# A change to a kernel

A Trainium2 kernel in raw Bass. Each change is traced through the code before it is run; then its result is given, and at the end why.

## The inputs

From the reference program:

~~~python
D_MODEL = 1024
BATCH = 1
SEQ = 512
DEPTH = 2
SSM_GROUP = 16
N_GROUPS = D_MODEL // SSM_GROUP
SSM_STATE = 64
N_HEADS = 16
HEAD_DIM = D_MODEL // N_HEADS
ATTN_DIM = N_HEADS * HEAD_DIM
D_FF = 4 * D_MODEL
Q_BLOCK = 128
N_A_LAYERS = DEPTH // 2
N_B_LAYERS = DEPTH - N_A_LAYERS
RMS_EPS = 1e-6
DT_MIN = 1e-3
DT_MAX = 1e-1
DEPTH_2 = 1
MEM_LEN = 256
DIFF_HEADS = 8
DIFF_HEAD_DIM = 64
DIFF_V_DIM = 2 * DIFF_HEAD_DIM
DIFF_QK_WIDTH = DIFF_HEADS * 2 * DIFF_HEAD_DIM
DIFF_WIDTH = DIFF_HEADS * DIFF_V_DIM
CONV_WIDTH = D_MODEL
CONV_K = 3
MEM_HEADS = 4
MEM_HEAD_DIM = 256
MEM_WIDTH = MEM_HEADS * MEM_HEAD_DIM
N_BRANCH = 3
D_FF_2 = 4 * D_MODEL
NORM_EPS = 1e-6
MASK_VALUE = -1e30
SPLIT_SIZES = (DIFF_QK_WIDTH, DIFF_QK_WIDTH, DIFF_WIDTH, 3 * CONV_WIDTH, MEM_WIDTH, N_BRANCH * D_MODEL)
SPLIT_POINTS = tuple(int(v) for v in np.cumsum(SPLIT_SIZES)[:-1])
PROJ_WIDTH = int(sum(SPLIT_SIZES))
_drawn_inputs = setup_inputs
def setup_inputs(seed=0):
    out = dict(first_inputs(seed))
    for name, value in second_inputs(seed + 1).items():
        if name != "x":
            out[name + "_2"] = value
    return out
def setup_inputs(seed=0):
    import zlib
    import numpy as np
    out = dict(_drawn_inputs(seed))
    spreads = {}
    factors = {'ssm_a_re': 64.0,
     'norm_mem_g_2': 8.0,
     'q_norm_g_2': 6.577,
     'k_norm_g_2': 6.163,
     'lam_k1_2': 2.997,
     'lam_q2_2': 24.141,
     'lam_k2_2': 64.0,
     'subln_g_2': 11.855,
     'mq_norm_g_2': 8.0,
     'mk_norm_g_2': 8.0,
     'norm_mlp_g_2': 3.802}
    for name, (base, spread) in spreads.items():
        noise = np.random.default_rng([zlib.crc32(name.encode()), seed]).standard_normal(out[name].shape)
        drawn = base * np.exp(spread * noise) if base else spread * noise
        out[name] = __import__('jax').numpy.asarray(drawn.astype(out[name].dtype))
    for name, factor in factors.items():
        out[name] = (out[name] * factor).astype(out[name].dtype)
    return out
~~~

## The kernel

This version passes the check below. Parts that the changes do not touch are left out, as marked.

~~~python
import math
from contextlib import ExitStack, contextmanager
import numpy as np
import concourse.bass as bass
from concourse import mybir
F32 = mybir.dt.float32
F32R = mybir.dt.float32r
ACT = mybir.ActivationFunctionType
ALU = mybir.AluOpType
AX = mybir.AxisListType
P = 128
D = 1024
L = 512
KC = D // P
TB = L // P
DFF = 4 * D
# ... lines 17 to 29 left out
HD = 64
DH = 8
MH = 4
ML = 256
MB = ML // P
STAGES = [("glu", 16)]
# ... lines 36 to 43 left out
FIRST, COUNT, NSLAB = {}, dict(STAGES), 0
for _n, _c in STAGES:
    FIRST[_n] = NSLAB
# ... lines 47 to 54 left out
class Slab:
    def __init__(self, at, idx, it, body):
        self.at, self.idx, self.it, self.body = at, idx, it, body
    def done(self, d=0):
        n = self.at + d + 1
        return n if self.it is None else self.it * self.body + n
    def raw_full(self, d=0):
        n = 16 * ((self.at + d) // RAW + 1)
        return n if self.it is None else self.it * (16 * self.body // RAW) + n
    def chunk(self, per=1):
        n = self.idx // per
        return n if self.it is None else self.it * (self.body // per) + n
class Counts:
    def __init__(self):
        self.n, self.it, self.per = {}, None, {}
    def up(self, sem, by=1):
        self.n[sem] = self.n.get(sem, 0) + by
        return self.now(sem)
    def now(self, sem, d=0):
        n = self.n.get(sem, 0) + d
        return n if self.it is None or not self.per.get(sem) else self.it * self.per[sem] + n
def loop(eng, cnt, times, per):
    before = {s: cnt.n.get(s, 0) for s in per}
    with eng.Fori(0, times) as it:
        cnt.it, cnt.per = it, per
        yield it
        cnt.it, cnt.per = None, {}
        for s, k in per.items():
            assert cnt.n.get(s, 0) - before[s] == k, (s, cnt.n.get(s, 0) - before[s], k)
            cnt.n[s] = before[s] + k * times
def slabs(eng, cnt, name, per, body=4, peel=0):
    first, count = FIRST[name], COUNT[name]
    if first + count == NSLAB:
        peel = count // body
    for s in range(peel * body):
        yield Slab(first + s, s, None, 0)
    turns = count // body - peel
    if count % body or turns < 2:
        for s in range(peel * body, count):
            yield Slab(first + s, s, None, 0)
        return
    for it in loop(eng, cnt, turns, per):
        for s in range(body):
            yield Slab(first + peel * body + s, peel * body + s, it, body)
def two_blocks(nc, a):
    ctx = ExitStack()
    base = 16512
    KB = 1024
    def at(name, off, shape, dt=F32):
        return nc.alloc_sbuf_tensor_at(name, [P] + list(shape), dt, offset=base + off)
    R = at("resid", 0, [KC, L])
# ... lines 106 to 108 left out
    M = at("merged", 48 * KB, [KC, L])
    P1, P2, P3, P4 = (64 + 32 * i for i in range(4))
    XH, XL = at("x_hi", P1 * KB, [KC, L], F32R), at("x_lo", (P1 + 16) * KB, [KC, L], F32R)
    AH, AL = at("a_hi", P2 * KB, [KC, L], F32R), at("a_lo", (P2 + 16) * KB, [KC, L], F32R)
    QH, QL = at("q_hi", P3 * KB, [KC, L], F32R), at("q_lo", (P3 + 16) * KB, [KC, L], F32R)
    KH, KL = at("k_hi", P4 * KB, [KC, L], F32R), at("k_lo", (P4 + 16) * KB, [KC, L], F32R)
    VH2, VL2 = at("v2_hi", P2 * KB, [TB, D], F32R), at("v2_lo", (P2 + 16) * KB, [TB, D], F32R)
    NE = TB * (TB + 1) // 2 * P
    FKH, FKL = at("fox_kh", P4 * KB, [2, L], F32R), at("fox_kl", (P4 + 4) * KB, [2, L], F32R)
# ... lines 118 to 120 left out
    FQ, FK = at("fox_fq", 48 * KB, [HEADS // 4, L], F32R), at("fox_fk", 56 * KB, [HEADS // 4, L], F32R)
    FNH, FNL = at("f_nh", (P3 + 8) * KB, [L], F32R), at("f_nl", (P3 + 10) * KB, [L], F32R)
    FPH, FPL = at("f_ph", (P3 + 12) * KB, [L], F32R), at("f_pl", (P3 + 14) * KB, [L], F32R)
    FZ, FS, FT, ONES16 = (at(n, (P3 + 24 + 2 * i) * KB, [L]) for i, n in enumerate(("f_z", "f_s", "f_t", "f_one")))
# ... lines 125 to 130 stand in the diff
    M_PH, M_PL = at("mem_ph", (P2 + 16) * KB, [MB, L], F32R), at("mem_pl", (P2 + 20) * KB, [MB, L], F32R)
    MKH, MKL = at("mk_hi", P4 * KB, [KC, ML], F32R), at("mk_lo", (P4 + 8) * KB, [KC, ML], F32R)
    MVH, MVL = at("mv_hi", (P4 + 16) * KB, [MB, D], F32R), at("mv_lo", (P4 + 24) * KB, [MB, D], F32R)
    so = 48 * KB
# ... lines 135 to 142 left out
    S = ss("ssm_s", G * NK * 4, [G, NK])
# ... lines 144 to 170 left out
    RB = sm("rms", [L])
    T, T2, SQ, ACC, PSQ = (sm(n, [L]) for n in ("t", "t2", "sq", "acc", "psq"))
    VAL = at("val", (P2 + 28) * KB, [L])
    ident = sm("ident", [P])
    onesd = sm("ones", [P])
    bo64 = sm("ones64", [P])
# ... lines 177 to 193 left out
    with ctx:
        LIN = [pb("lin0"), pb("lin1")]
# ... lines 196 to 200 left out
        def sem(name):
            return ctx.enter_context(nc.semaphore(name))
        s_raw = [sem(f"raw_full{i}") for i in range(RAW)]
        s_hi, s_lo = sem("w_hi_done"), sem("w_lo_done")
        s_used, s_evac = sem("slab_used"), sem("slab_evac")
        s_x, s_hid = sem("x_ready"), sem("hid_ready")
        s_t, s_h = sem("t_ready"), sem("h_ready")
        s_step, s_astep, s_pstep = sem("dve_step"), sem("act_step"), sem("pool_step")
        s_in = [sem(f"in{i}") for i in range(7)]
        s_out = sem("out_written")
        s_ss, s_ms, s_v, s_rt = sem("sumsq_ready"), sem("meansq_ready"), sem("var_ready"), sem("root_ready")
        s_sig, s_sq, s_tp = sem("sig_ready"), sem("square_ready"), sem("transposed")
        s_const = sem("consts_ready")
        s_rows, s_frow = sem("f_rows"), sem("f_ready")
        s_sc, s_mx, s_e, s_p = sem("scores_done"), sem("max_ready"), sem("exp_ready"), sem("probs_ready")
        s_ph, s_pl, s_o, s_oh = sem("probs_hi"), sem("probs_lo"), sem("attn_out"), sem("attn_hi")
        s_tab, s_b0, s_dk, s_cl, s_wt, s_wtt, s_wi = (sem(n) for n in ("tables_ready", "b0_ready", "d_diag_ready", "cl_ready", "wt_ready", "wt_transposed", "wi_ready"))
        s_k, s_kp, s_vk, s_vr, s_yk, s_yr = (sem(n) for n in ("kernels_done", "kp_ready", "inflow_done", "inflow_read", "within_done", "within_read"))
        s_mt = [sem(f"mt_full{i}") for i in range(2)]
        s_u, s_usq, s_ug, s_usum = (sem(n) for n in ("u_ready", "u_squares", "u_gain", "u_sum"))
        s_state, s_y2, s_z = (sem(n) for n in ("states_ready", "y2_done", "z_ready"))
        s_zd, s_zb = ([sem(f"{n}{i}") for i in range(ZP)] for n in ("z_dram", "zb_full"))
# ... lines 223 to 228 stand in the diff
        block = ctx.enter_context(nc.Block())
        def done(*stages):
            return STOP in stages
        @block.sync
        def _(sp):
# ... lines 234 to 246 left out
            with sp.Fori(1, turns) as it:
                for s in range(RAW):
                    sp.wait_ge(s_lo, it * RAW + (s + 1 - RAW))
# ... lines 250 to 253 left out
            if STOP is None:
                for n in range(KC):
                    sp.wait_ge(s_evac, NSLAB - KC + n + 1)
                    sp.dma_start(a["out"][:, n, :], R[:, n, :]).then_inc(s_out, 16)
                sp.wait_ge(s_out, 16 * KC)
            else:
                sp.wait_ge(s_xdone, 1)
                src = {"mrg1": M, "mrg2": M, "mrg3": M}.get(STOP, R)
                sp.dma_start(a["out"], src[:]).then_inc(s_out, 16)
                sp.wait_ge(s_out, 16)
# ... lines 264 to 278 stand in the diff
                    nc.tensor.matmul(out, WH[:, b, w], xh[:, k, 0:cols], start=(k == 0), stop=False)
                    nc.tensor.matmul(out, WH[:, b, w], xl[:, k, 0:cols], start=False, stop=False)
                    last = nc.tensor.matmul(out, WL[:, b, w], xh[:, k, 0:cols], start=False, stop=(k == KC - 1))
                last.then_inc(s_used, 1)
# ... lines 283 to 291 stand in the diff
                for b in range(h * BATCHES // 2, (h + 1) * BATCHES // 2):
                    last = nc.tensor.matmul(AUX[:], bo16, Y[:, b * GB:(b + 1) * GB, :].rearrange("p g k -> p (g k)"),
                                            start=(b == 0), stop=(b == BATCHES - 1))
# ... lines 295 to 312 left out
            pe.sem_inc(s_wtt, 1)
# ... lines 314 to 344 left out
            for b in range(BATCHES):
# ... lines 346 to 351 left out
                                            CL[:, g, 1:CH + 1, :].rearrange("p j c -> p (j c)"),
                                            S[:, g, :], start=True, stop=True)
# ... lines 354 to 372 stand in the diff
                c.up(s_hid, KC * QUARTERS)
            mlp("mlp1")
            if done("mlp1"): return
            def to_keys(name, xh, xl, cols=L, blocks=TB):
# ... lines 377 to 382 left out
                for sl in slabs(pe, c, name, {s_x: 4}, peel=1):
                    def mid():
                        pe.wait_ge(s_evac, sl.done(-1))
                        turn((T, T2)[(sl.idx + 1) % 2], c.now(s_x, -1))
                    linear(sl, xh, xl, cols, mid if before else None)
                    before = sl
# ... lines 389 to 397 stand in the diff
                for qb in (q for bank in BANKS for q in bank):
                    n = (qb + 1) * P
# ... lines 400 to 420 left out
            def causal_values(out, vh, vl, ph, pl, cols):
                for kb in range(TB):
# ... lines 423 to 425 left out
                    dst = out[:, kb * P:L]
# ... lines 427 to 429 left out
                last.then_inc(s_o, 1)
# ... lines 431 to 443 left out
            X0 = c.now(s_x)
            SPLITS = 5
# ... lines 446 to 449 left out
            pe.wait_ge(s_x, X0 + 2)
# ... lines 451 to 453 left out
            for pair in range(HEADS // 2):
# ... lines 455 to 472 left out
                if more:
                    pe.wait_ge(s_x, x + 3)
                    fox_scores(2 * pair + 2)
# ... lines 476 to 498 stand in the diff
            pe.wait_ge(s_x, c.now(s_x))
            def dif_scores(h, comp):
                causal_scores(QH[:, h, :], QL[:, h, :], KH[:, h, :], KL[:, h, :], slice(HD * comp, HD * comp + HD), None)
# ... lines 502 to 504 left out
            for h in range(DH):
# ... lines 506 to 514 left out
                if h + 1 < DH:
                    pe.wait_ge(s_e, c.up(s_e, TB))
# ... lines 517 to 535 stand in the diff
            head_norm("mem_q", onesd, XH, XL, L, 2)
            pe.wait_ge(s_x, c.up(s_x, KC))
# ... lines 538 to 548 left out
            for h in range(MH):
# ... lines 550 to 560 left out
                if h >= 1:
                    pe.wait_ge(s_x, c.now(s_x, 2 * h))
                for j in range(2):
                    cols = slice((2 * h + j) * P, (2 * h + j + 1) * P)
                    for kb in range(MB):
                        nc.tensor.matmul((LIN[0], TR[2])[j][:], MVH[:, kb, cols], M_PH[:, kb, :], start=(kb == 0), stop=False)
# ... lines 567 to 577 stand in the diff
            c = Counts()
            def split_hi(sl):
                if sl.at + 2 >= NSLAB: return
                b, r = (sl.at + 2) % 2, (sl.at + 2) % RAW
                act.wait_ge(s_raw[r], sl.raw_full(2))
                if sl.at >= 0:
                    act.wait_ge(s_used, sl.done())
                nc.scalar.activation(WH[:, b, :], raw[:, r, :], ACT.Copy).then_inc(s_hi, 1)
            def f32(ap):
                return ap.bitcast(F32)
            def hi(dst, src, scale=1.0):
                nc.scalar.activation(dst, src, ACT.Copy, scale=scale).then_inc(s_h, 1)
            def root(y, ms, per=D, ready=s_ms):
                act.wait_ge(ready, c.up(ready))
                nc.scalar.activation(y, ms, ACT.Abs_reciprocal_sqrt, bias=epsc[:, PERS.index(per):PERS.index(per) + 1]).then_inc(s_rt, 1)
            act.dma_start(T2[:, 0:5 * G], a["ssm_s"]).then_inc(s_in[0], 16)
            for dst, name in ((Bre, "b_re"), (Bim, "b_im")):
                act.dma_start(dst[:], a[name]).then_inc(s_in[5], 16)
            for dst, name in ((Cre, "c_re"), (Cim, "c_im")):
                act.dma_start(dst[:], a[name]).then_inc(s_in[4], 16)
# ... lines 598 to 607 left out
            for h in range(2):
                g = slice(h * G // 2, (h + 1) * G // 2)
                nc.scalar.activation(Y[:, g, :], U[:, g, :], ACT.Square).then_inc(s_usq, 1)
# ... lines 611 to 668 left out
            def row(t, n):
                return t[:, bass.ds(n, 1), :].rearrange("p a t -> p (a t)") if not isinstance(n, int) else t[:, n, :]
            def gain(name, n):
                v = vec[name]
                return v[:, bass.ds(n, 1)] if not isinstance(n, int) else v[:, n:n + 1]
            act.wait_ge(s_in[2], 32)
            for sl in slabs(act, c, "glu", {s_t: 2}, peel=1):
                split_hi(sl)
                if sl.idx % 2:
                    n = sl.chunk(2)
                    act.wait_ge(s_used, sl.done())
                    nc.scalar.activation(SQ[:].rearrange("p (k j) -> p j k", j=CH),
                                         LIN[sl.at % 2][:].rearrange("p (j k) -> p j k", j=CH), ACT.Sigmoid).then_inc(s_sig, 1)
                    act.wait_ge(s_t, c.up(s_t))
                    hi(row(XH, n), row(R, n), gain("mlp0", n))
            if done("glu"): return
            def mlp(name, next_gain):
                root(RB[:], AUX[:])
                buf = (AH, QH)
                for part in ("up0", "up1", "down0", "up2", "down1", "up3", "down2", "down3"):
                    q = int(part[-1])
                    up = part[:-1] == "up"
                    for sl in slabs(act, c, f"{name}.{part}", {s_t: 4} if up else {}):
                        split_hi(sl)
                        if up:
                            act.wait_ge(s_t, c.up(s_t))
# ... lines 695 to 701 left out
            def keys(name, dst, blocks=TB):
                for sl in slabs(act, c, name, {s_tp: 4}):
                    split_hi(sl)
                    act.wait_ge(s_tp, c.up(s_tp))
                    hi(dst[:, 0:blocks, bass.ds(sl.chunk() * P, P)], TR[0][:, 0:blocks * P].rearrange("p (b d) -> p b d", b=blocks))
# ... lines 707 to 716 stand in the diff
                    act.dma_start(dst[32 * q + r:32 * q + r + 1, :, :].bitcast(F32), src[q:HEADS:4, :].bitcast(F32)).then_inc(s_frow, 16)
            def causal_exps(E, comp=0):
# ... lines 719 to 723 left out
            def causal_hi(dst):
                act.wait_ge(s_tp, c.up(s_tp))
                for bank, n in ((0, L), (1, L), (2, 2 * P)):
                    nc.scalar.activation(dst[:, bank * L:bank * L + n], TR[bank][:, 0:n], ACT.Copy).then_inc(s_ph, 1)
            def fox_out(par, ch):
# ... lines 729 to 745 stand in the diff
            for pair in range(HEADS // 2):
                more, j = pair + 1 < HEADS // 2, 3 * pair + 3
                if more:
                    fox_in(j, QH[:, pair + 1, :])
# ... lines 750 to 770 left out
            root(RB[:], AUX[:])
            act.dma_start(lamv[:], a["lamv"]).then_inc(s_in[3], 16)
# ... lines 773 to 778 stand in the diff
                    for i in range(first, first + group):
                        act.wait_ge(s_t, c.up(s_t))
                        hi(dst[:, i, :], bufs[i % len(bufs)][:, 0:cols])
                for i in range(COUNT[name]):
                    sl = Slab(FIRST[name] + i, i, None, 0)
                    act.wait_ge(s_evac, sl.done())
                    nc.scalar.activation(SQ[:, 0:cols], bufs[i % len(bufs)][:, 0:cols], ACT.Square).then_inc(s_sq, 1)
                    if i and i % group == 0:
                        his(i - group)
                    split_hi(sl)
                    if i % group == group - 1:
                        root(ACC[:, 0:cols], AUX[:, 0:cols], per)
                    else:
                        act.wait_ge(s_ms, c.up(s_ms))
                his(COUNT[name] - group)
# ... lines 794 to 798 left out
            def dif_out(n):
                act.wait_ge(s_t, c.up(s_t))
                hi(QH[:, n, :], T[:])
            causal_exps(D_E[0], 0)
            for h in range(DH):
                conv = [Slab(FIRST["conv"] + 3 * h + i, 3 * h + i, None, 0) for i in range(3)]
# ... lines 805 to 813 left out
                act.wait_ge(s_t, c.up(s_t))
                hi(KH[:, h, :], CY[:, h, :])
                act.wait_ge(s_o, c.up(s_o))
                nc.scalar.activation(T[:], TR[0][:], ACT.Copy).then_inc(s_oh, 1)
                nc.scalar.activation(SQ[:], TR[0][:], ACT.Square).then_inc(s_sq, 1)
                root(ACC[:], AUX[:], 2 * HD)
            dif_out(DH - 1)
# ... lines 821 to 843 stand in the diff
            def mem_exps():
                for qb in range(TB):
                    act.wait_ge(s_mx, c.up(s_mx))
                    nc.scalar.activation(M_E[:, qb, :], SC[qb][:, 0:ML], ACT.Exp,
                                         bias=mx[:, 0, qb:qb + 1], accum_out=sums[:, 0, qb:qb + 1]).then_inc(s_e, 1)
            def mem_head(n, more):
# ... lines 850 to 854 left out
                for j in range(2):
                    act.wait_ge(s_o, c.up(s_o))
                    nc.scalar.activation(row(QH, n * 2 + j), (LIN[0], TR[2])[j][:], ACT.Copy).then_inc(s_oh, 1)
# ... lines 858 to 866 left out
        def _(dve):
            c = Counts()
            TT, STT, TS = nc.vector.tensor_tensor, nc.vector.scalar_tensor_tensor, nc.vector.tensor_scalar
            def after(ins):
                ins.then_inc(s_step, 1)
                dve.wait_ge(s_step, c.up(s_step))
            def f32(ap):
                return ap.bitcast(F32)
            def split_lo(sl):
                if sl.at + 2 >= NSLAB: return
                b, r = (sl.at + 2) % 2, (sl.at + 2) % RAW
                dve.wait_ge(s_hi, sl.done(2))
                TT(WL[:, b, :], raw[:, r, :], f32(WH[:, b, :]), ALU.subtract).then_inc(s_lo, 1)
            def lo(dst, src, h, ready, scale=1.0):
                dve.wait_ge(s_h, c.up(s_h))
                STT(out=dst, in0=src, scalar=scale, in1=f32(h), op0=ALU.mult, op1=ALU.subtract).then_inc(ready, 1)
                c.up(ready)
            def row(t, n):
                return t[:, bass.ds(n, 1), :].rearrange("p a t -> p (a t)") if not isinstance(n, int) else t[:, n, :]
            def gain(name, n):
                v = vec[name]
                return v[:, bass.ds(n, 1)] if not isinstance(n, int) else v[:, n:n + 1]
            def split_read():
                dve.wait_ge(s_x, c.now(s_x))
# ... lines 891 to 1039 left out
            if done("glu"):
                dve.sem_inc(s_xdone, 1)
                return
            def mlp(name, next_gain):
                inv_rms(RB[:], AUX[:])
                hid = ((AH, AL), (QH, QL))
                for part in ("up0", "up1", "down0", "up2", "down1", "up3", "down2", "down3"):
# ... lines 1047 to 1049 left out
                    for sl in slabs(dve, c, f"{name}.{part}", {s_t: 4, s_h: 4, s_hid: 4} if up else {s_h: 4 * len(next_gain), s_x: 4 * len(next_gain)} if last else {}):
                        dve.wait_ge(s_used, sl.done())
                        n = sl.chunk()
                        if up:
                            TT(T[:], LIN[sl.at % 2][:], RB[:], ALU.mult).then_inc(s_evac, 1)
                            dve.wait_ge(s_evac, sl.done())
                            STT(out=T2[:], in0=T[:], scalar=0.0, in1=T[:], op0=ALU.max, op1=ALU.mult).then_inc(s_t, 1)
                            split_lo(sl)
                            dve.wait_ge(s_t, c.up(s_t))
                            h, l = hid[q % 2]
                            lo(row(l, n), T2[:], row(h, n), s_hid)
                        else:
                            dve.wait_ge(s_evac, sl.done(-1))
                            TT(row(R, n), row(R, n), LIN[sl.at % 2][:], ALU.add).then_inc(s_evac, 1)
# ... lines 1064 to 1068 left out
                dve.wait_ge(s_evac, FIRST[name + ".down3"] + KC)
            mlp("mlp1", (("mix1", XH, XL), ("kv", AH, AL)))
            if done("mlp1"):
                dve.sem_inc(s_xdone, 1)
                return
            def keys(name, rb, h, l, cols=L, blocks=TB):
                for sl in slabs(dve, c, name, {s_h: 4, s_x: 4}):
                    dve.wait_ge(s_used, sl.done())
                    TT((T, T2)[sl.idx % 2][:, 0:cols], LIN[sl.at % 2][:, 0:cols], rb, ALU.mult).then_inc(s_evac, 1)
                    split_lo(sl)
# ... lines 1079 to 1084 stand in the diff
            TT(FZ[hd, :], LIN[f_slab.at % 2][hd, :], RB[hd, :], ALU.mult).then_inc(s_evac, 1)
            split_lo(f_slab)
# ... lines 1087 to 1095 stand in the diff
                                               op0=ALU.mult, op1=ALU.subtract))
            after(nc.vector.tensor_copy(FNH[hd, :], FT[hd, :]))
            after(TT(FNL[hd, :], FT[hd, :], f32(FNH[hd, :]), ALU.subtract))
# ... lines 1099 to 1117 left out
                    TS(e, e, rs[:, 0, qb:qb + 1], None, ALU.mult).then_inc(s_p, 1)
            def fox_out(par, ch):
                rows = slice(HD * par, HD * par + HD)
# ... lines 1121 to 1139 stand in the diff
            for pair in range(HEADS // 2):
                more, j, n = pair + 1 < HEADS // 2, 3 * pair + 3, (pair + 1) % 2
                fox_probs()
# ... lines 1143 to 1157 left out
            def residual(name, g):
                for sl in slabs(dve, c, name, {s_h: 4, s_x: 4}):
                    n = sl.chunk()
                    dve.wait_ge(s_used, sl.done())
                    TT(row(R, n), row(R, n), LIN[sl.at % 2][:], ALU.add).then_inc(s_evac, 1)
# ... lines 1163 to 1166 left out
            if done("fox"):
                dve.sem_inc(s_xdone, 1)
                return
            mlp("mlp2", ())
            if done("mlp2"):
# ... lines 1172 to 1183 stand in the diff
                after(TT(T[:, 0:HD], lamv[:, 2 * i * HD:(2 * i + 1) * HD], lamv[:, (2 * i + 1) * HD:(2 * i + 2) * HD], ALU.mult))
                r = nc.vector.tensor_reduce(lam2[:, i:i + 1], T[:, 0:HD], axis=AX.X, op=ALU.add)
                if i == 0:
# ... lines 1187 to 1193 left out
            for n in ("mq0", "mq1", "mk0", "mk1"):
                scale = (2 * P / D) ** 0.5 * ((2 * P) ** -0.5 if n[1] == "q" else 1.0)
                i = TS(col[n], col[n], scale, None, ALU.mult)
            after(i)
            def head_norm(name, rb, gs, h, l, bufs, cols=L, group=1, per=D):
                def los(first):
                    for i in range(first, first + group):
                        lo(l[:, i, :], bufs[i % len(bufs)][:, 0:cols], h[:, i, :], s_x)
                for i in range(COUNT[name]):
                    sl = Slab(FIRST[name] + i, i, None, 0)
                    dve.wait_ge(s_used, sl.done())
                    split_read()
                    TT(bufs[i % len(bufs)][:, 0:cols], LIN[sl.at % 2][:, 0:cols], rb, ALU.mult).then_inc(s_evac, 1)
                    if i and i % group == 0:
                        los(i - group)
                    split_lo(sl)
                    if i % group < group - 1:
                        continue
                    inv_rms(ACC[:, 0:cols], AUX[:, 0:cols], cols, per)
                    dve.wait_ge(s_evac, sl.done())
                    for j in range(group):
                        s = bufs[(i - group + 1 + j) % len(bufs)][:, 0:cols]
                        STT(out=s, in0=s, scalar=col[gs[j]], in1=ACC[:, 0:cols], op0=ALU.mult, op1=ALU.mult).then_inc(s_t, 1)
                        c.up(s_t)
                los(COUNT[name] - group)
# ... lines 1219 to 1230 left out
            def dif_norm():
                inv_rms(ACC[:], AUX[:], L, 2 * HD)
                dve.wait_ge(s_oh, c.up(s_oh))
                STT(out=T[:], in0=T[:], scalar=col["sub"], in1=ACC[:], op0=ALU.mult, op1=ALU.mult).then_inc(s_t, 1)
# ... lines 1235 to 1238 left out
            for h in range(DH):
                conv = [Slab(FIRST["conv"] + 3 * h + i, 3 * h + i, None, 0) for i in range(3)]
# ... lines 1241 to 1245 left out
                dve.wait_ge(s_used, conv[0].done())
                TT(u, LIN[conv[0].at % 2][:], RB[:], ALU.mult).then_inc(s_evac, 1)
# ... lines 1248 to 1250 left out
                dve.wait_ge(s_used, conv[1].done())
                dve.wait_ge(s_evac, conv[0].done())
                TT(u, LIN[conv[1].at % 2][:], u, ALU.mult).then_inc(s_evac, 1)
                split_lo(conv[1])
                dve.wait_ge(s_evac, conv[1].done())
# ... lines 1256 to 1262 left out
                dve.wait_ge(s_used, conv[2].done())
                TT(y, LIN[conv[2].at % 2][:], y, ALU.mult).then_inc(s_evac, 1)
                split_lo(conv[2])
                dve.wait_ge(s_evac, conv[2].done())
                TT(y, y, RB[:], ALU.mult).then_inc(s_t, 1)
                c.up(s_t)
                lo(KL[:, h, :], y, KH[:, h, :], s_x)
            dif_norm()
# ... lines 1271 to 1317 stand in the diff
            def mem_max():
                for qb in range(TB):
# ... lines 1320 to 1322 left out
            def mem_head(n, more):
# ... lines 1324 to 1333 left out
                for j in range(2):
                    dve.wait_ge(s_oh, c.up(s_oh))
                    TT(row(QL, n * 2 + j), (LIN[0], TR[2])[j][:], f32(row(QH, n * 2 + j)), ALU.subtract).then_inc(s_x, 1)
# ... lines 1337 to 1342 left out
            if done("mrg3"):
                dve.sem_inc(s_xdone, 1)
# ... lines 1345 to 1348 left out
        def _(pool):
            c = Counts()
            g_ = nc.gpsimd
            def after(ins):
                ins.then_inc(s_pstep, 1)
                pool.wait_ge(s_pstep, c.up(s_pstep))
# ... lines 1355 to 1378 left out
            g_.tensor_tensor(V[:], U[:], SA["gain"].unsqueeze(2).to_broadcast([P, G, NK]), ALU.mult).then_inc(s_ug, 1)
# ... lines 1380 to 1384 left out
            for b in range(BATCHES):
# ... lines 1386 to 1393 left out
                g_.tensor_tensor(clb, clb, TC[:], ALU.add).then_inc(s_cl, 1)
            def square_sum(src, n, cols=L):
                if isinstance(n, int) and n == 0:
                    after(g_.tensor_tensor(ACC[:, 0:cols], src, src, ALU.mult))
                else:
                    after(g_.tensor_tensor(PSQ[:, 0:cols], src, src, ALU.mult))
                    after(g_.tensor_tensor(ACC[:, 0:cols], ACC[:, 0:cols], PSQ[:, 0:cols], ALU.add))
            for n in range(KC):
                pool.wait_ge(s_t, c.up(s_t))
                square_sum(R[:, n, :], n)
            pool.sem_inc(s_ss, 1)
            if done("glu"): return
            def residual_squares(stage):
                for n in range(KC):
                    pool.wait_ge(s_evac, FIRST[stage] + n + 1)
                    square_sum(R[:, n, :], n)
                pool.sem_inc(s_ss, 1)
# ... lines 1411 to 1413 left out
            after(g_.memset(FK[:].bitcast(F32), 1.0))
            pool.sem_inc(s_rows, 1)
            residual_squares("fox_o")
# ... lines 1417 to 1428 stand in the diff
            pool.sem_inc(s_ss, 1)
            if done("mrg3"): return
            residual_squares("merge_o")
TWO_PI = (6.28125, float(np.float32(0.0019350051879882812)), float(np.float32(2 * math.pi - 6.28125 - 0.0019350051879882812)))
NEXT = {"glu": "mlp1.up0", "mlp1": "fox_f", "fox": "mlp2.up0", "mlp2": "dif_q", "mrg1": "conv_o", "mrg2": "mem_k", "mrg3": "merge_o"}
def kernel(**inputs):
# ... lines 1435 to 1438 left out
    def cols(w):
        return w.reshape(KC, P, -1, P).transpose(2, 1, 0, 3).reshape(-1, P, D)
    def weave(*parts):
        return np.stack(parts, axis=1).reshape(-1, P, D)
    def mlp(w1, w2):
        up, down = cols(w1), [cols(w2[q * D:(q + 1) * D]) for q in range(QUARTERS)]
        ups = [up[q * KC:(q + 1) * KC] for q in range(QUARTERS)]
        return [ups[0], ups[1], down[0], ups[2], down[1], ups[3], down[2], down[3]]
    glu = cols(x["ssm_w_glu"][0])
# ... lines 1448 to 1451 left out
    part = [win[i * KC:(i + 1) * KC] for i in range(10)]
    w = np.concatenate(
# ... lines 1454 to 1462 stand in the diff
        return v.reshape(KC, P).T
    bg = x["b_gate_2"][0]
    vecs = dict(mlp0=x["mlp_norm"][0], mix1=x["mix_norm"][1], kv=x["kv_norm"], mlp1=x["mlp_norm"][1],
                final=x["final_norm"], mix_2=x["norm_mix_g_2"][0], memg=x["norm_mem_g_2"][0],
# ... lines 1467 to 1488 left out
    arrays = dict(
# ... lines 1490 to 1494 left out
        mem=x["mem_2"][0].T.reshape(KC, P, ML).transpose(1, 0, 2))
# ... lines 1496 to 1502 left out
~~~

## The check

Each version is built for the chip and then run in the instruction-level simulator with its race detector on. The run must end, and the outputs must be finite and agree with the reference within bounds. A version can fail by a data race, a semaphore race, a deadlock, NaN or inf, wrong values, a read of memory that it has not written, or a refusal by the build. The simulator fills memory that was never written with NaN and refuses most reads of bytes that still belong to an earlier tile.

## Change 1, to the kernel above

~~~diff
--- before.py
+++ after.py
@@ -125,6 +125,7 @@
     D_E = [at(f"dif_e{i}", (48 + 5 * i) * KB, [NE]) for i in range(2)]
     D_PL, D_PH = at("dif_pl", 53 * KB, [NE], F32R), at("dif_ph", 58 * KB, [NE], F32R)
     CU, CY = at("conv_u", P4 * KB, [KC, L]), at("conv_y", (P4 + 16) * KB, [KC, L])
+    XQ = at("x_sq", P2 * KB, [KC, L])
     MX = at("mem_x", P2 * KB, [KC, ML])
     MXH, MXL = at("mem_xh", (P2 + 8) * KB, [KC, ML], F32R), at("mem_xl", (P2 + 16) * KB, [KC, ML], F32R)
     M_E = at("mem_e", (P2 + 8) * KB, [TB, ML])
@@ -223,6 +224,7 @@
         s_mg, s_scan = sem("merged_ready"), sem("scan_step")
         s_ysum = sem("y_sum")
         s_memin = sem("mem_in")
+        s_xq = sem("x_squared")
         s_xdone = sem("x_squares")
         s_ln = sem("ln_ready")
         maskf = RB[:, 0:P]
@@ -264,15 +266,15 @@
         @block.tensor
         def _(pe):
             c = Counts()
-            def linear(sl, xh, xl, cols=L, mid=None, chunks=None):
+            def linear(sl, xh, xl, cols=L, mid=None, ready=None):
                 b = (sl.at) % 2
                 pe.wait_ge(s_lo, sl.done())
                 if sl.at >= 2:
                     pe.wait_ge(s_evac, sl.done(-2))
                 out = LIN[b][:, 0:cols]
                 for k in range(KC):
-                    if chunks is not None:
-                        pe.wait_ge(chunks, k + 1)
+                    if ready is not None:
+                        pe.wait_ge(s_x, ready(k))
                     if k == 3 and mid is not None:
                         mid()
                     w = slice(k * P, (k + 1) * P)
@@ -283,9 +285,17 @@
             def mean_square(cols=L, wait=True):
                 pe.wait_ge(s_ss, c.up(s_ss))
                 nc.tensor.matmul(AUX[:, 0:cols], onesd[:], ACC[:, 0:cols], start=True, stop=True).then_inc(s_ms, 1)
-            def stage(name, xh, xl, cols=L, body=4, peel=0):
-                for sl in slabs(pe, c, name, {}, body, peel):
-                    linear(sl, xh, xl, cols)
+            def chunks(n=KC, per=1):
+                x0 = c.now(s_x)
+                c.up(s_x, n)
+                return lambda k: x0 + per * (k + 1)
+            def stage(name, xh, xl, cols=L, ready=None, norm=False):
+                first = ready is not None
+                for sl in slabs(pe, c, name, {}, peel=int(first)):
+                    linear(sl, xh, xl, cols, ready=ready if first else None)
+                    if first and norm:
+                        mean_square()
+                    first = False
             pe.wait_ge(s_const, 1)
             for h in range(2):
                 pe.wait_ge(s_usq, h + 1)
@@ -354,19 +364,17 @@
                 last.then_inc(s_y2, 1)
                 if b == 0:
                     within(BATCHES - 1)
-            c.up(s_x, KC)
-            for sl in slabs(pe, c, "glu", {}, peel=1):
-                linear(sl, QH, QL, chunks=s_x if sl.at == 0 and sl.it is None else None)
+            stage("glu", QH, QL, ready=chunks())
             if done("glu"): return
             def mlp(name):
-                pe.wait_ge(s_x, c.up(s_x, KC))
-                mean_square()
+                ready = chunks()
                 hid0 = c.now(s_hid)
                 buf = [(AH, AL), (QH, QL)]
                 for part in ("up0", "up1", "down0", "up2", "down1", "up3", "down2", "down3"):
                     q = int(part[-1])
                     if part[:-1] == "up":
-                        stage(f"{name}.{part}", XH, XL)
+                        stage(f"{name}.{part}", XH, XL, L, ready, True)
+                        ready = None
                     else:
                         pe.wait_ge(s_hid, hid0 + KC * (q + 1))
                         stage(f"{name}.{part}", *buf[q % 2])
@@ -389,9 +397,7 @@
                     c.up(s_x)
                 pe.wait_ge(s_evac, FIRST[name] + COUNT[name])
                 turn(T2, c.now(s_x, -1))
-            pe.wait_ge(s_x, c.up(s_x, 2 * KC))
-            mean_square()
-            stage("fox_f", AH, AL)
+            stage("fox_f", AH, AL, L, chunks(2 * KC, 2), True)
             def prob_place(kb):
                 return [(0, 0, 0), (1, 0, L), (2, 0, 2 * L), (1, 3 * P, L + 3 * P)][kb]
             def causal_scores(qh, ql, kh, kl, rows, extra):
@@ -476,23 +482,23 @@
                     pe.wait_ge(s_evac, nxt[2].done())
                     values_turn()
             c.up(s_x, SPLITS * HEADS // 2)
-            pe.wait_ge(s_x, c.now(s_x))
-            stage("fox_o", QH, QL)
+            stage("fox_o", QH, QL, ready=lambda k: X0 + 3 + SPLITS * k + (4 if k < KC - 1 else 2))
             if done("fox"): return
             mlp("mlp2")
             if done("mlp2"): return
             mean_square()
-            pe.wait_ge(s_x, c.up(s_x, KC))
-            mean_square()
-            def head_norm(name, ones, xh, xl, cols=L, group=1):
+            def head_norm(name, ones, xh, xl, cols=L, group=1, ready=None):
                 def means(i):
                     pe.wait_ge(s_sq, c.up(s_sq))
                     nc.tensor.matmul(AUX[:, 0:cols], ones[:], SQ[:, 0:cols],
                                      start=i % group == 0, stop=i % group == group - 1).then_inc(s_ms, 1)
                 for i in range(COUNT[name]):
-                    linear(Slab(FIRST[name] + i, i, None, 0), xh, xl, cols, (lambda: means(i - 1)) if i else None)
+                    linear(Slab(FIRST[name] + i, i, None, 0), xh, xl, cols, (lambda: means(i - 1)) if i else None,
+                           None if i else ready)
+                    if i == 0 and ready is not None:
+                        mean_square()
                 means(COUNT[name] - 1)
-            head_norm("dif_q", bo64, XH, XL)
+            head_norm("dif_q", bo64, XH, XL, ready=chunks())
             head_norm("dif_k", bo64, XH, XL)
             c.up(s_x, 2 * KC)
             to_keys("dif_v", XH, XL)
@@ -517,19 +523,21 @@
                     dif_scores(h + 1, 1)
                 pe.wait_ge(s_sq, c.up(s_sq))
                 nc.tensor.matmul(AUX[:], onesd[:], SQ[:], start=True, stop=True).then_inc(s_ms, 1)
-            pe.wait_ge(s_x, c.up(s_x, 2 * DH))
+            c.up(s_x, 2 * DH)
             def mixed(name, xh, xl):
-                for sl in slabs(pe, c, name, {}):
+                for sl in slabs(pe, c, name, {}, peel=1):
                     if sl.idx % 2 == 0:
+                        linear(sl, XH, XL)
+                    else:
+                        if sl.idx == 1:
+                            pe.wait_ge(s_x, c.now(s_x))
                         linear(sl, xh, xl)
-                    else:
-                        linear(sl, XH, XL)
             mixed("dif_o", QH, QL)
             if done("mrg1"): return
+            c.up(s_x, KC)
+            mean_square(ML)
             mixed("conv_o", KH, KL)
             if done("mrg2"): return
-            pe.wait_ge(s_x, c.up(s_x, KC))
-            mean_square(ML)
             head_norm("mem_k", onesd, MXH, MXL, ML, 2)
             c.up(s_x, KC)
             to_keys("mem_v", MXH, MXL, ML, MB)
@@ -567,11 +575,10 @@
                         nc.tensor.matmul((LIN[0], TR[2])[j][:], MVH[:, kb, cols], M_PL[:, kb, :], start=False, stop=False)
                         last = nc.tensor.matmul((LIN[0], TR[2])[j][:], MVL[:, kb, cols], M_PH[:, kb, :], start=False, stop=(kb == MB - 1))
                     last.then_inc(s_o, 1)
-            pe.wait_ge(s_x, c.up(s_x, KC))
+            c.up(s_x, KC)
             mixed("mem_o", QH, QL)
             if done("mrg3"): return
-            pe.wait_ge(s_x, c.up(s_x, KC))
-            stage("merge_o", KH, KL)
+            stage("merge_o", KH, KL, ready=chunks())
             mlp("mlp3")
         @block.scalar
         def _(act):
@@ -707,10 +714,18 @@
             root(RB[:], AUX[:])
             split_hi(Slab(FIRST["fox_f"], 0, None, 0))
             hd = slice(0, HEADS)
+            def fox_in(j, dst):
+                sl = Slab(FIRST["fox_qkv"] + j, j, None, 0)
+                split_hi(sl)
+                if j % 3 < 2:
+                    act.wait_ge(s_evac, sl.done())
+                    hi(dst, T[:])
             act.wait_ge(s_v, c.up(s_v))
             nc.scalar.activation(FT[hd, :], FS[hd, :], ACT.Exp, scale=-1.0).then_inc(s_rt, 1)
+            fox_in(0, QH[:, 0, :])
             act.wait_ge(s_v, c.up(s_v))
             nc.scalar.activation(FT[hd, :], FT[hd, :], ACT.Ln).then_inc(s_rt, 1)
+            fox_in(1, FKH[:, 0, :])
             act.wait_ge(s_rows, 2)
             for q in range(4):
                 for r, (dst, src) in enumerate(((FQ, FPH), (FQ, FPL), (FK, FNH), (FK, FNL))):
@@ -729,17 +744,9 @@
                 rows = slice(HD * par, HD * par + HD)
                 act.wait_ge(s_o, c.up(s_o))
                 nc.scalar.activation(row(QH[rows], ch), TR[0][rows, :], ACT.Copy).then_inc(s_oh, 1)
-            def fox_in(j, dst):
-                sl = Slab(FIRST["fox_qkv"] + j, j, None, 0)
-                split_hi(sl)
-                if j % 3 < 2:
-                    act.wait_ge(s_evac, sl.done())
-                    hi(dst, T[:])
             def fox_v_hi(par):
                 act.wait_ge(s_tp, c.up(s_tp))
                 hi(FVH[:, par].rearrange("p b d -> p (b d)"), TR[1][:])
-            fox_in(0, QH[:, 0, :])
-            fox_in(1, FKH[:, 0, :])
             fox_in(2, None)
             causal_exps(F_E)
             fox_v_hi(0)
@@ -773,6 +780,7 @@
             for n in range(KC):
                 act.wait_ge(s_t, c.up(s_t))
                 hi(XH[:, n, :], R[:, n, :], vec["mix_2"][:, n:n + 1])
+                nc.scalar.activation(XQ[:, n, :], R[:, n, :], ACT.Square).then_inc(s_xq, 1)
             root(RB[:], AUX[:])
             def head_norm(name, dst, bufs, cols=L, group=1, per=D):
                 def his(first):
@@ -821,23 +829,25 @@
             def mixed(name, b, last=False):
                 for sl in slabs(act, c, name, {s_mg: 2}):
                     split_hi(sl)
-                    if sl.idx % 2:
+                    if sl.idx % 2 == 0:
                         act.wait_ge(s_evac, sl.done())
                         nc.scalar.activation(SQ[:], T[:], ACT.Sigmoid, bias=gain(b, sl.chunk(2))).then_inc(s_sig, 1)
+                    else:
                         merged = c.up(s_mg)
                         if last:
                             act.wait_ge(s_mg, merged)
                             hi(row(KH, sl.chunk(2)), row(M, sl.chunk(2)))
+            act.wait_ge(s_evac, FIRST["conv"] + COUNT["conv"])
+            act.wait_ge(s_o, c.now(s_o))
+            act.dma_start(MX[:], a["mem"]).then_inc(s_memin, 16)
             mixed("dif_o", "bg0")
             if done("mrg1"): return
-            mixed("conv_o", "bg1")
-            if done("mrg2"): return
-            act.wait_ge(s_evac, FIRST["mem_k"])
-            act.dma_start(MX[:], a["mem"]).then_inc(s_memin, 16)
             act.wait_ge(s_memin, 16)
             for n in range(KC):
                 hi(MXH[:, n, :], MX[:, n, :], vec["memg"][:, n:n + 1])
             root(MRB[:], AUX[:, 0:ML])
+            mixed("conv_o", "bg1")
+            if done("mrg2"): return
             head_norm("mem_k", MKH, MBUF, ML, 2, 2 * P)
             keys("mem_v", MVH, MB)
             head_norm("mem_q", QH, MBUF, L, 2, 2 * P)
@@ -1079,6 +1089,15 @@
                     s = bass.ds(sl.chunk() * P, P)
                     lo(l[:, 0:blocks, s], TR[0][:, 0:cols].rearrange("p (b d) -> p b d", b=blocks), h[:, 0:blocks, s], s_x)
             inv_rms(RB[:], AUX[:])
+            def fox_in(j, scale, h, l):
+                sl = Slab(FIRST["fox_qkv"] + j, j, None, 0)
+                dve.wait_ge(s_used, sl.done())
+                split_read()
+                STT(out=(T if h is not None else T2)[:], in0=LIN[sl.at % 2][:], scalar=scale, in1=RB[:],
+                    op0=ALU.mult, op1=ALU.mult).then_inc(s_evac, 1)
+                split_lo(sl)
+                if h is not None:
+                    lo(l, T[:], h, s_x)
             f_slab = Slab(FIRST["fox_f"], 0, None, 0)
             hd = slice(0, HEADS)
             dve.wait_ge(s_used, f_slab.done())
@@ -1087,9 +1106,11 @@
             dve.wait_ge(s_evac, f_slab.done())
             after(TS(FZ[hd, :], FZ[hd, :], COLT[hd, 0:1], None, ALU.add))
             STT(out=FS[hd, :], in0=FZ[hd, :], scalar=-1.0, in1=FZ[hd, :], op0=ALU.mult, op1=ALU.max).then_inc(s_v, 1)
+            fox_in(0, HD ** -0.5, QH[:, 0, :], QL[:, 0, :])
             dve.wait_ge(s_rt, c.up(s_rt))
             TS(FT[hd, :], FT[hd, :], 1.0, None, ALU.add).then_inc(s_v, 1)
             nc.vector.memset(ONES16[hd, :], 1.0)
+            fox_in(1, 1.0, FKH[:, 0, :], FKL[:, 0, :])
             dve.wait_ge(s_rt, c.up(s_rt))
             after(STT(out=FS[hd, :], in0=FZ[hd, :], scalar=0.0, in1=FT[hd, :], op0=ALU.min, op1=ALU.subtract))
             after(nc.vector.tensor_tensor_scan(out=FT[hd, :], data0=ONES16[hd, :], data1=FS[hd, :], initial=0.0,
@@ -1121,19 +1142,8 @@
                 dve.wait_ge(s_oh, c.up(s_oh))
                 TT(row(QL[rows], ch), TR[0][rows, :], f32(row(QH[rows], ch)), ALU.subtract).then_inc(s_x, 1)
                 c.up(s_x)
-            def fox_in(j, scale, h, l):
-                sl = Slab(FIRST["fox_qkv"] + j, j, None, 0)
-                dve.wait_ge(s_used, sl.done())
-                split_read()
-                STT(out=(T if h is not None else T2)[:], in0=LIN[sl.at % 2][:], scalar=scale, in1=RB[:],
-                    op0=ALU.mult, op1=ALU.mult).then_inc(s_evac, 1)
-                split_lo(sl)
-                if h is not None:
-                    lo(l, T[:], h, s_x)
             def fox_v_lo(par):
                 lo(FVL[:, par].rearrange("p b d -> p (b d)"), TR[1][:], FVH[:, par].rearrange("p b d -> p (b d)"), s_x)
-            fox_in(0, HD ** -0.5, QH[:, 0, :], QL[:, 0, :])
-            fox_in(1, 1.0, FKH[:, 0, :], FKL[:, 0, :])
             fox_in(2, 1.0, None, None)
             causal_max()
             fox_v_lo(0)
@@ -1172,12 +1182,12 @@
                 dve.sem_inc(s_xdone, 1)
                 return
             inv_rms(RB[:], AUX[:])
-            for n in range(KC):
-                STT(out=R[:, n, :], in0=R[:, n, :], scalar=gain("final", n), in1=RB[:], op0=ALU.mult, op1=ALU.mult).then_inc(s_t, 1)
-                c.up(s_t)
-            dve.wait_ge(s_t, c.now(s_t))
-            for n in range(KC):
-                lo(XL[:, n, :], R[:, n, :], XH[:, n, :], s_x, gain("mix_2", n))
+            for n in range(KC + 1):
+                if n < KC:
+                    STT(out=R[:, n, :], in0=R[:, n, :], scalar=gain("final", n), in1=RB[:], op0=ALU.mult, op1=ALU.mult).then_inc(s_t, 1)
+                    c.up(s_t)
+                if n:
+                    lo(XL[:, n - 1, :], R[:, n - 1, :], XH[:, n - 1, :], s_x, gain("mix_2", n - 1))
             inv_rms(RB[:], AUX[:])
             dve.wait_ge(s_in[3], 16)
             for i in range(2):
@@ -1271,47 +1281,43 @@
             dif_lo(DH - 1)
             def mixed(name, first=False, last=False):
                 per = {s_sig: 2, s_mg: 2}
-                if not first:
-                    per[s_step] = 2
                 if last:
                     per.update({s_h: 2, s_x: 2})
-                for sl in slabs(dve, c, name, per, peel=int(first)):
+                for sl in slabs(dve, c, name, per):
                     dve.wait_ge(s_used, sl.done())
                     if sl.idx % 2 == 0:
-                        if c.n.get(s_mg, 0):
-                            dve.wait_ge(s_mg, c.now(s_mg))
-                        nc.vector.tensor_copy(VAL[:], LIN[sl.at % 2][:]).then_inc(s_evac, 1)
+                        TT(T[:], LIN[sl.at % 2][:], RB[:], ALU.mult).then_inc(s_evac, 1)
                         split_lo(sl)
                         continue
                     n = sl.chunk(2)
-                    TT(T[:], LIN[sl.at % 2][:], RB[:], ALU.mult).then_inc(s_evac, 1)
-                    split_lo(sl)
                     dve.wait_ge(s_sig, c.up(s_sig))
-                    dve.wait_ge(s_evac, sl.done())
                     if first:
-                        TT(row(M, n), VAL[:], SQ[:], ALU.mult).then_inc(s_mg, 1)
+                        TT(row(M, n), LIN[sl.at % 2][:], SQ[:], ALU.mult).then_inc(s_evac, 1)
+                        split_lo(sl)
+                        dve.sem_inc(s_mg, 1)
                         c.up(s_mg)
                         continue
-                    after(TT(T2[:], VAL[:], SQ[:], ALU.mult))
+                    TT(T2[:], LIN[sl.at % 2][:], SQ[:], ALU.mult).then_inc(s_evac, 1)
+                    split_lo(sl)
+                    dve.wait_ge(s_evac, sl.done())
                     TT(row(M, n), row(M, n), T2[:], ALU.add).then_inc(s_mg, 1)
                     merged = c.up(s_mg)
                     if last:
                         dve.wait_ge(s_mg, merged)
                         lo(row(KL, n), row(M, n), row(KH, n), s_x)
             mixed("dif_o", first=True)
-            dve.wait_ge(s_mg, c.now(s_mg))
             if done("mrg1"):
-                after(nc.vector.memset(T[:, 0:1], 0.0))
-                dve.sem_inc(s_xdone, 1)
-                return
-            mixed("conv_o")
-            if done("mrg2"):
                 after(nc.vector.memset(T[:, 0:1], 0.0))
                 dve.sem_inc(s_xdone, 1)
                 return
             for n in range(KC):
                 lo(MXL[:, n, :], MX[:, n, :], MXH[:, n, :], s_x, gain("memg", n))
             inv_rms(MRB[:], AUX[:, 0:ML], ML)
+            mixed("conv_o")
+            if done("mrg2"):
+                after(nc.vector.memset(T[:, 0:1], 0.0))
+                dve.sem_inc(s_xdone, 1)
+                return
             head_norm("mem_k", MRB[:], ["mk0", "mk1"], MKH, MKL, MBUF, ML, 2, 2 * P)
             keys("mem_v", MRB[:], MVH, MVL, ML, MB)
             head_norm("mem_q", RB[:], ["mq0", "mq1"], QH, QL, MBUF, L, 2, 2 * P)
@@ -1417,12 +1423,13 @@
             if done("fox"): return
             residual_squares("mlp2.down3")
             if done("mlp2"): return
-            c.up(s_t, 2 * DFF // P)
-            for n in range(KC):
-                pool.wait_ge(s_t, c.up(s_t))
-                square_sum(R[:, n, :], n)
+            pool.wait_ge(s_xq, 2)
+            after(g_.tensor_tensor(ACC[:], XQ[:, 0, :], XQ[:, 1, :], ALU.add))
+            for n in range(2, KC):
+                pool.wait_ge(s_xq, n + 1)
+                after(g_.tensor_tensor(ACC[:], ACC[:], XQ[:, n, :], ALU.add))
             pool.sem_inc(s_ss, 1)
-            if done("mrg1", "mrg2"): return
+            if done("mrg1"): return
             pool.wait_ge(s_memin, 16)
             for n in range(KC):
                 square_sum(MX[:, n, :], n, ML)
@@ -1454,9 +1461,9 @@
         [weave(glu[0:KC], glu[KC:])] + mlp(x["mlp_w1"][0], x["mlp_w2"][0])
         + [cols(forget), weave(cols(x["attn_wq"][0]), cols(kvf[:, 0:D]), cols(kvf[:, D:2 * D])), cols(x["attn_wo"][0])]
         + mlp(x["mlp_w1"][1], x["mlp_w2"][1])
-        + [part[0], part[1], part[2], weave(part[3], part[5], part[4]), weave(cols(x["w_attn_o_2"][0]), part[7]),
-           weave(cols(x["w_conv_o_2"][0]), part[8]), cols(x["w_mem_kv_2"][0]), part[6],
-           weave(cols(x["w_mem_o_2"][0]), part[9]), cols(x["w_o_2"][0])]
+        + [part[0], part[1], part[2], weave(part[3], part[5], part[4]), weave(part[7], cols(x["w_attn_o_2"][0])),
+           weave(part[8], cols(x["w_conv_o_2"][0])), cols(x["w_mem_kv_2"][0]), part[6],
+           weave(part[9], cols(x["w_mem_o_2"][0])), cols(x["w_o_2"][0])]
         + mlp(x["w_mlp_in_2"][0], x["w_mlp_out_2"][0]))
     assert w.shape[0] == NSLAB
     def feat(v):
~~~

### Trace

**1. Hunks in order.**
- `XQ` is new, at P2, 8·512·4 = 16 KiB. `s_xq` is a new semaphore.
- `linear` takes `ready(k)` on `s_x`. `chunks()` and `stage(..., ready, norm)` wait per chunk and put `mean_square` after the first slab. They serve glu, mlp up0, fox_f, fox_o, merge_o and dif_q.
- `mixed` on PE runs the gate slab (XH) first and waits on `s_x` only at idx 1. The weaves swap to match.
- The memory norm (MX load, MXH/MXL, MRB, AUX) moves ahead of conv_o.
- `fox_in(0)` and `fox_in(1)` move into the forget-gate chain on ACT and DVE.
- The final/mix_2 norm is interleaved, with squares on ACT into XQ and sums on Pool into ACC.
- - DVE `mixed` drops VAL, and its even-slab `s_mg` wait and its `s_step` wait go.

**2. Per-chunk counts.** For glu, `x0` = 0 and chunk k waits for k+1, as the old code did. For mlp1 up0, `x0` = 8 gives waits 9 to 16. fox_f uses `chunks(2*KC, 2)`: the passing DVE call lists mix1 (XH, XL) then kv (AH, AL), two increments per n, so AL chunk k is covered by 2(k+1). At k = 7 the wait is all 16, which also covers XH for fox_qkv. `ready` is used only when `first`, and then `peel=1`, so its slab lies outside any `Fori` and `c.up(s_ss)` counts once. With count 8 one turn remains, which is below 2, so the rest unrolls.

**3. Does the late mean_square close a cycle?** In mlp, ACT `root(RB, AUX)` waits `s_ms`, and PE gives it after slab 0. Slab 0 needs `s_lo` for itself, made two slabs earlier, `s_evac` of older slabs, and `s_x` from the preceding stage. None waits on RB. For dif_q, DVE makes all eight `lo` increments before `inv_rms(RB...)`, so slab 0 can finish. No cycle appears.

**4. fox_o waits.** Five splits per pair fit q, k, v and two output halves, with three before the loop. The bounds are X0+3+5k+4, and X0+3+35+2 = X0+40 for k = 7, equal to 5·8. For k < 7 this needs the second output half among the first four increments of its trip. The order on DVE is in omitted lines. The PE line `pe.wait_ge(s_x, x + 3)` before the next pair's scores is consistent with out, q, k first. No fault is printed here.

**5. fox_in moved.** ACT order is Exp, fox_in(0), wait `s_v`, Ln, fox_in(1), rows. DVE is `s_v`, fox_in(0), wait `s_rt`, `s_v`, fox_in(1), wait `s_rt`. Each ACT wait in fox_in is on `s_evac` from the matching DVE call, and each DVE `lo` is on `s_h` from the matching ACT call, so both orders agree. Bytes: QH chunk 0 is P3 to P3+2, QL chunk 0 is P3+16 to +18; FNH to FPL lie at P3+8 to +16 and FZ to ONES16 at P3+24 to +32, disjoint. FKH and FKL are in P4. T is reused only after `s_h` shows ACT's read done. Whether PE issues these qkv slabs before any wait for `s_frow` is in omitted lines.

**6. XQ.** P2 held AH, last read by PE in down2 of mlp2. ACT writes XQ after `s_t` from DVE, which follows `inv_rms`, which follows the PE matmul after down3; the Trainium skill's TensorE page says matmuls complete in program order. Pool waits `s_xq` 2, then n+1, before each read, and `after` orders the sums in ACC. VH2 takes the bytes in dif_v, after the `s_ss` and `s_ms` chain. In DVE's loop, `lo` for n−1 waits `s_h`, which ACT gives only after `s_t` for R[n−1]; that closes the removed `s_t` wait.

**7. Early memory norm.** MX's DMA overwrites VH2. ACT first passes the last `s_o`, after the final value matmuls, and also the conv evacuations. MXH (P2+8..16) and MXL (P2+16..24) cover VH2/VL2, dead by the same wait. Pool then writes ACC: was DVE still reading it in `dif_norm`? That STT increments `s_t`, and `dif_out(DH - 1)` waits for it before the DMA starts, so no. PE `mean_square(ML)` overwrites AUX after `s_ss`, downstream of ACT's last root. The `s_h` and `s_ms` orders match on both sides. MRB's address is omitted; it already had to survive mem_k and mem_v scratch.

**8. mixed on DVE and ACT.** Even slab: T = gate·RB, `s_evac`. ACT waits that, writes SQ, `s_sig`. Odd slab: DVE waits `s_sig`, then reads SQ and LIN. Next even: T may be rewritten since `s_sig` proved ACT's read done; ACT's next SQ write waits `s_evac` for the following slab, a count including the earlier M or T2 instruction. idx 0, 1, 2 and 15 all follow this.

Does `dve.sem_inc(s_mg, 1)` signal an unfinished M write? The PSUM page says a sequencer increment is no completion. Yet the M write carries `s_evac`, and conv_o's `dve.wait_ge(s_evac, sl.done())` covers it before M is read. Waits on `s_mg` occur only in mem_o: the first value is 8+8+1 = 17, so every earlier increment must have landed. conv_o's M write is counted in that semaphore too, but mem_o reads it before waiting; many DVE instructions and waits on later DVE increments lie between, such as `inv_rms` and `s_evac`, on an engine whose queue that page calls strict FIFO.

**9. PE mixed before `s_x`.** The sharpest case is mem_o: the last head's outputs sit in LIN[0] and TR[2], read by ACT and DVE, and the full `s_x` wait is now only at idx 1. Which bank does slab 0 write? Counts: glu 16, mlp 64, fox_f 1, then 24, 8, 64, 8, 8, 8, 24, 16, 16, 8, 8, 8. Only fox_f is odd, so FIRST of mem_o is odd and slab 0 takes LIN[1]. Slab 1 takes LIN[0], after `pe.wait_ge(s_x, c.now(s_x))`, which follows DVE's reads, themselves after ACT's `s_oh`. In dif_o, slab 0 is guarded by `s_evac` of two slabs back. For conv_o at idx 1 the count includes eight MXL increments, which DVE makes before entering conv_o; no cycle. KH rows of merge overwrite MKH only after slab 1, hence after all mem matmuls.

**10. Weights and biases.** Gates part[7], [8], [9] are at even places, read with XH; the bias `gain(b, sl.chunk(2))` has idx//2, unchanged between a pair. SQ times LIN needs only one PSUM input, which is legal. Pool's operands XQ and ACC are SBUF. merge_o's `chunks()` follows the eight mem increments, matching `lo(row(KL, n)...)` in n order.

**11. Weighing.** No printed line yields a fault. The riskiest new access is mem_o slab 0 beside the pending LIN[0] reads, closed by odd parity and the idx 1 wait. Residual doubt lies in omitted fox lines. The forecast is that the check is passed.

Verdict before the run: it passes the check (chance of passing: 82 in 100).

### Result

The version failed with a data race.

~~~text
PsumBankConflict: PSUM bank conflict (core 0): DVE READ(lin1) and the earlier PE WRITE(lin1) both use PSUM bank 1, partitions 0-31, and nothing orders them: the earlier instruction is PE instruction #2420 and engine DVE is only synchronized with PE instructions through #2410.
Prior Instruction I-2229 :  PE Matmult out=[dt.float32@lin1_set:[[512, 128], [1, 512]]] in=[dt.float32r@x_hi_54_set+1536:[[4096, 128], [1, 512]], dt.float32r@w_hi_51_set+1408:[[2048, 128], [1, 128]]] start_tensor_calc=False stop_tensor_calc=False tile_size=(128, 128) tile_position=(0, 0) 
Current Instruction I-14698 : DVE TensorScalarPtr wait:S[x_ready]>=34 out=[dt.float32@t2_130_set:[[512, 128], [1, 512]]] in=[dt.float32@lin1_set:[[512, 128], [1, 512]], 1, dt.float32@rms_128_set:[[512, 128], [1, 512]]] op0=AluOpType.mult reverse0=False op1=AluOpType.mult reverse1=False apply_transpose=False is_tensor_scalar_addr=False is_scalar_tensor_tensor=True is_tensor_tensor_scan=False negate_second_output=False  update:S[slab_evac]++1
~~~

## Trying a fix

The message has DVE reading `lin1` in `fox_in(2, 1.0, None, None)` (output T2, `x_ready` at 34) while PE writes it; DVE's knowledge of PE ends at #2410. `fox_f` has one slab, number 80. The change's `peel=int(first)` makes `slabs` yield `range(peel * body)`, four, without regard to `count`. PE therefore runs 80 to 83 under `fox_f`, raising `slab_used` to 84, before the real slab 81. DVE's wait for slab 83 is thus met by the false slab ending at #2410. #2420 is then the tenth matmul of real slab 81: k = 3, `x_hi`, odd buffer. A repair must never peel beyond the stage's count. Bounding `peel` in `slabs` covers every caller; the other printed peeled stages have at least eight slabs.

~~~diff
--- before.py
+++ after.py
@@ -87,4 +87,5 @@
     if first + count == NSLAB:
         peel = count // body
+    peel = min(peel, count // body)
     for s in range(peel * body):
         yield Slab(first + s, s, None, 0)
~~~

For `fox_f`, `peel` becomes 0 and the unrolled branch yields exactly slab 80, still outside any loop and still followed by `mean_square`. `slab_used` then matches the slab numbers, so `fox_in(2)` waits for the real slab 83. Stages of 8, 16 or 24 slabs keep their peel. No count or space grows. The remaining risk is a fault hidden so far: the omitted fox order, the early memory norm, or the thinned waits in `mixed`. Passing is more likely than not. Chance of passing: 73 in 100.

The patched version failed with a data race.

~~~text
RaceCondition: Single-core race (core 0)
WRITE(t_129) without proper synchronization with prior op READ(t_129) which is DVE instruction #1482, but this WRITE is only synchronized with DVE instructions through #1481.
Prior Instruction I-16990 : DVE TensorScalarPtr wait:S[h_ready]>=176 out=[dt.float32r@q_lo_59_set+3584:[[4096, 128], [1, 512]]] in=[dt.float32@t_129_set:[[512, 128], [1, 512]], 1, dt.float32@q_hi_58_set+3584:[[4096, 128], [1, 512]]] op0=AluOpType.mult reverse0=False op1=AluOpType.subtract reverse1=False apply_transpose=False is_tensor_scalar_addr=False is_scalar_tensor_tensor=True is_tensor_tensor_scan=False negate_second_output=False  update:S[x_ready]++1
[cut]
~~~

### A second try, on top of the first

The first fault is gone; another that it hid now shows. The message is cut, but names the earlier access: DVE #1482, the `lo` of `dif_lo(DH - 1)`, reads T and writes chunk 7 of `q_lo`, raising `x_ready`. The write is likely `TT(T[:], ...)` at idx 0 of `mixed("dif_o", first=True)`, known only through #1481. Before the change, T was first written at idx 1, while PE had waited for every `s_x` before its first slab, so `s_used` carried that order. Now the gate runs first and PE waits at idx 1. DVE must itself wait for its own `s_x` before the first T write. `split_read()` does this, and leaves PE's late wait intact. Placed in `mixed`, it guards all three calls; later T writes follow `s_sig`.

~~~diff
--- before.py
+++ after.py
@@ -1285,4 +1285,5 @@
                 if last:
                     per.update({s_h: 2, s_x: 2})
+                split_read()
                 for sl in slabs(dve, c, name, per):
                     dve.wait_ge(s_used, sl.done())
~~~

The wait asks only for increments from DVE instructions already issued, whose inputs do not depend on the coming slabs, so no cycle arises. It stands outside the loop and changes no count. T2 in conv_o and mem_o looks safe: `s_sig` follows the gate's `s_evac`, a later DVE instruction than the last T2 read. What remains is the untested tail: the early memory norm, the T and SQ handovers, and mem_o beside the last head's reads. Passing is favoured. Chance of passing: 77 in 100.

The patched version passed the check.

The run confirms both patches together. The bounded `peel` was tried alone, and the first race was gone; the patched version was not run on a chip. `split_read()` supplies the missing order: DVE's gate in dif_o waits for its own splits. The second message is cut before it prints the write, so that this write is the gate's `TT` is inferred. The runs show that the detector objects to it, not that a chip would go wrong there. It also runs before conv_o and mem_o, where its need is untested. That #1482 is `dif_lo`'s `lo` rests on left-out lines.

## Why change 1 failed

Two rules decide. The first comes from the code: PE must raise `s_used` once per slab on which both engines agree. Before the change, `stage("fox_f", AH, AL)` had peel 0 and gave one slab.

A chip would be harmed by the first fault: the Trainium skill's PSUM page says a TensorE write and a VectorE access to one bank and quadrant at once raise `PSUM_COLLISION`. The early count 82 also hands `fox_in(0)` a product of AH from the extra slab 81.

The second rule is read from the second run, with the cut write taken to be DVE's: program order on DVE does not satisfy the race detector for a write to bytes that an earlier DVE instruction reads. A wait or an explicit drain has to show that reader, or a later DVE compute instruction, complete.

The trace in hindsight. Step 2 fell short: "With count 8 one turn remains, which is below 2, so the rest unrolls." That is true of count 8, but the step worked through no other count, though it names fox_f among the stages given `ready`. It did not ask whether `peel * body` can exceed the count.

Step 9 wrote "Only fox_f is odd" after listing its count as 1, and DVE's `f_slab = Slab(FIRST["fox_f"], 0, None, 0)` shows the other side handling one. Step 5 matched ACT with DVE but did not compare PE's `s_used` increments with the `sl.done()` waits of `fox_in`. Step 11 was therefore false in saying that no printed line yields a fault: `slabs` and the new `stage` are both printed.

Step 8 was false in saying that idx 0 follows its argument. No `s_sig` of the same stage precedes idx 0, so in dif_o its reuse of T rests on earlier readers, which that step did not check. The second run showed one of them unordered. Step 9 noted that the full `s_x` wait had moved to idx 1 on PE, but did not ask what that wait had given DVE through `s_used`.

To carry over. When a change passes a peel count to a shared slab generator, run it for the smallest stage that now receives it, and compare the number of slabs each engine yields, since one extra `s_used` lets later waits pass early. When a wait moves later on one engine, check which reuse on another engine it had ordered.
